# A change to a kernel

A Trainium2 kernel in Tile. Each change is traced through the code before it is run; then its result is given, and at the end why.

## The inputs

From the reference program:

~~~python
D_MODEL = 1024
BATCH = 1
SEQ = 2048
DEPTH = 1
CHUNK = 64
D_MLSTM = D_MODEL // 2
D_POOL = D_MODEL - D_MLSTM
N_HEADS = 4
HEAD_DIM = D_MLSTM // N_HEADS
CONV_WIDTH = 4
POOL_WINDOWS = (2, 4, 8, 16)
N_POOL_GROUPS = len(POOL_WINDOWS)
POOL_GROUP_DIM = D_POOL // N_POOL_GROUPS
N_EXPERT_GROUPS = 4
EXPERTS_PER_GROUP = 8
N_EXPERTS = N_EXPERT_GROUPS * EXPERTS_PER_GROUP
TOP_K = 2
D_EXPERT = D_MODEL // 2
MOE_BLOCK = 128
EPS = 1e-6
COL_U = 0
COL_V = COL_U + D_MLSTM
COL_O = COL_V + D_MLSTM
COL_I = COL_O + D_MLSTM
COL_F = COL_I + N_HEADS
COL_P = COL_F + N_HEADS
IN_COLS = COL_P + D_POOL
kernel_name = "hybrid_mlstm_pool_hmoe_block"
_drawn_inputs = setup_inputs
def setup_inputs(seed: int = 0) -> dict:
    key = jax.random.key(seed)
    ks = jax.random.split(key, 28)
    L = DEPTH
    def nrm(k, shape, scale):
        return jax.random.normal(k, shape, jnp.float32) * scale
    return {
        'x': nrm(ks[0], (BATCH, SEQ, D_MODEL), 1.0),
        'c': nrm(ks[1], (BATCH, D_MODEL), 1.0),
        'ada_w': nrm(ks[2], (L, D_MODEL, 6 * D_MODEL), D_MODEL ** -0.5),
        'ada_b': nrm(ks[3], (L, 6 * D_MODEL), 0.02),
        'norm1_g': 1.0 + nrm(ks[4], (L, D_MODEL), 0.02),
        'w_in': nrm(ks[5], (L, D_MODEL, IN_COLS), D_MODEL ** -0.5),
        'conv_w': nrm(ks[6], (L, CONV_WIDTH, D_MLSTM), CONV_WIDTH ** -0.5),
        'conv_b': nrm(ks[7], (L, D_MLSTM), 0.02),
        'w_q': nrm(ks[8], (L, N_HEADS, HEAD_DIM, HEAD_DIM), HEAD_DIM ** -0.5),
        'w_k': nrm(ks[9], (L, N_HEADS, HEAD_DIM, HEAD_DIM), HEAD_DIM ** -0.5),
        'b_igate': nrm(ks[10], (L, N_HEADS), 0.1),
        'b_fgate': jnp.linspace(3.0, 6.0, N_HEADS, dtype=jnp.float32)[None, :] + nrm(ks[11], (L, N_HEADS), 0.1),
        'mlstm_norm_g': 1.0 + nrm(ks[12], (L, D_MLSTM), 0.02),
        'mlstm_skip': 1.0 + nrm(ks[13], (L, D_MLSTM), 0.1),
        'w_pool': nrm(ks[14], (L, N_POOL_GROUPS, POOL_GROUP_DIM, POOL_GROUP_DIM), POOL_GROUP_DIM ** -0.5),
        'b_pool': nrm(ks[15], (L, D_POOL), 0.02),
        'pool_scale': 1.0 + nrm(ks[16], (L, D_POOL), 0.1),
        'w_out': nrm(ks[17], (L, D_MODEL, D_MODEL), D_MODEL ** -0.5),
        'norm2_g': 1.0 + nrm(ks[18], (L, D_MODEL), 0.02),
        'w_router_group': nrm(ks[19], (L, D_MODEL, N_EXPERT_GROUPS), D_MODEL ** -0.5),
        'b_router_group': nrm(ks[20], (L, N_EXPERT_GROUPS), 0.01),
        'w_router_expert': nrm(ks[21], (L, D_MODEL, N_EXPERTS), D_MODEL ** -0.5),
        'b_router_expert': nrm(ks[22], (L, N_EXPERTS), 0.01),
        'w_expert_gate': nrm(ks[23], (L, N_EXPERTS, D_MODEL, D_EXPERT), D_MODEL ** -0.5),
        'w_expert_up': nrm(ks[24], (L, N_EXPERTS, D_MODEL, D_EXPERT), D_MODEL ** -0.5),
        'w_expert_down': nrm(ks[25], (L, N_EXPERTS, D_EXPERT, D_MODEL), D_EXPERT ** -0.5),
        'final_g': 1.0 + nrm(ks[26], (D_MODEL,), 0.02),
    }
def setup_inputs(seed=0):
    import zlib
    import numpy as np
    out = dict(_drawn_inputs(seed))
    spreads = {}
    factors = {'b_igate': 200.0,
     'mlstm_norm_g': 3.791,
     'b_pool': 3.513,
     'b_router_group': 14.089,
     'b_router_expert': 15.047,
     'final_g': 21.64,
     'norm2_g': 2.682}
    for name, (base, spread) in spreads.items():
        noise = np.random.default_rng([zlib.crc32(name.encode()), seed]).standard_normal(out[name].shape)
        drawn = base * np.exp(spread * noise) if base else spread * noise
        out[name] = jnp.asarray(drawn.astype(out[name].dtype))
    for name, factor in factors.items():
        out[name] = (out[name] * factor).astype(out[name].dtype)
    return out
~~~

## The kernel

This version passes the check below. Parts that the changes do not touch are left out, as marked.

~~~python
from contextlib import ExitStack
import concourse.bass as bass
import concourse.tile as tile
from concourse import mybir
from concourse.bass import ds
from concourse._compat import with_exitstack
F32 = mybir.dt.float32
F32R = mybir.dt.float32r
BF16 = mybir.dt.bfloat16
I32 = mybir.dt.int32
AF = mybir.ActivationFunctionType
OP = mybir.AluOpType
AX = mybir.AxisListType
PSUM = bass.MemoryType.PSUM
DRAM = bass.MemoryType.DRAM
P = 128
T = 2048
D = 1024
DM = 512
NH = 4
DH = 128
EPS = 1e-6
NE = 32
NGR = 4
EPG = 8
DE = 512
KT = D // P
CH = 512
NT = CH // P
NC = T // CH
CAP = T
FAR = 1.0e38
COL_U, COL_V, COL_O, COL_I, COL_P = 0, 512, 1024, 1536, 1544
WINDOWS = (2, 4, 8, 16)
# ... lines 35 to 41 stand in the diff
    return bass.AP(tensor=ap.tensor, offset=ap.offset, ap=[[0, parts], [1, n]])
@with_exitstack
def body(ctx, tc, x, c, ada_w, ada_b, norm1_g, w_in, conv_w, conv_b, w_q, w_k, b_igate, b_fgate,
         mlstm_norm_g, mlstm_skip, w_pool, b_pool, pool_scale, w_out, norm2_g, w_rg, b_rg, w_re, b_re,
         w_eg, w_eu, w_ed, final_g, out):
    nc = tc.nc
    V, S, G, PE, SP = nc.vector, nc.scalar, nc.gpsimd, nc.tensor, nc.sync
    x2 = x.rearrange("b s d -> (b s) d")
    o2 = out.rearrange("b s d -> (b s) d")
    dram = ctx.enter_context(tc.tile_pool(name="dram", bufs=1, space=DRAM))
    acc = dram.tile([T, D], F32, name="acc")
    h2d = dram.tile([T, D], F32, name="h2d")
    table = dram.tile([NE * CAP, 2], F32, name="table")
    const = ctx.enter_context(tc.tile_pool(name="const", bufs=1))
    ident = const.tile([P, P], F32, name="ident")
    V.memset(ident, 1.0)
    G.affine_select(ident, ident, pattern=[[-1, P]], compare_op=OP.is_equal, fill=0.0, base=0, channel_multiplier=1)
# ... lines 59 to 62 left out
    G.iota(base_e, pattern=[[CAP, NE]], base=0, channel_multiplier=0, allow_small_or_imprecise_dtypes=True)
    carry = const.tile([P, NE], F32, name="carry")
    V.memset(carry, 0.0)
    slots = const.tile([P, NB, 2, NE], F32, name="slots")
# ... lines 67 to 72 left out
    rank_at = [0] * NE
    for at, n, first_rank, step in ((slice(0, 2), 2, NE - 1, -1), (slice(2, NE, 2), NE // 2 - 1, NE // 2 - 1, 1),
                                    (slice(NE - 1, NE), 1, 0, 1), (slice(3, NE - 1, 4), NE // 4 - 1, 1, 1),
                                    (slice(5, NE, 4), NE // 4 - 1, NE // 2 - 2, -1)):
        rank_at[at] = [first_rank + step * i for i in range(n)]
        for b in range(NB):
            G.iota(place[:, b, at], pattern=[[step, n]], base=first_rank, channel_multiplier=0,
                   allow_small_or_imprecise_dtypes=True)
    def full_at(q):
# ... lines 82 to 89 stand in the diff
        tok = slots[:, b, 0, cols]
        pin(V.tensor_scalar(gix[b][:, cols], tok, float(T - 1), None, op0=OP.min))
        pin(V.tensor_copy(six[b][:, cols], tok))
    hx = ctx.enter_context(tc.tile_pool(name="hx", bufs=1))
    sel = const.tile([P, 2, NE], F32, name="sel")
# ... lines 95 to 99 left out
    cnt_p = const.tile([1, NE], I32, name="cnt_p")
# ... lines 101 to 105 left out
    def rsqrt(pool, v, shape, name, pin=lambda i: i):
# ... lines 107 to 109 left out
        for _ in range(3):
            pin(V.scalar_tensor_tensor(t, v, -0.5, y, op0=OP.mult, op1=OP.mult))
            pin(V.tensor_tensor(t, t, y, op=OP.mult))
            pin(V.scalar_tensor_tensor(y, t, 1.5, y, op0=OP.add, op1=OP.mult))
        return y
    def split(hi, lo, src, lo_eng=None):
        i = S.activation(hi, src, AF.Copy)
        j = (lo_eng or V).tensor_tensor(lo, src, hi.bitcast(F32), op=OP.subtract)
# ... lines 118 to 124 stand in the diff
            return self.pools[self.of_tag.get(tag, 2)].tile(shape, dtype, name=name, tag=tag, bufs=bufs)
    class Banks:
        pool = None
        def tile(self, shape, dtype, name, tag=None, bufs=1):
            return self.pool.tile(shape, dtype, name=name, tag=tag or name, bufs=bufs) if self.pool else big(shape)
    wb, ps = Tiles(), Banks()
# ... lines 131 to 133 left out
    raws, units, xgs, loads, gathers, scats = {}, {}, {}, [], [], []
    def load(e):
        if e >= NE:
            return
        q = nc.values_load((ids if e > 1 else first_ids)[0:1, e:e + 1], engines=(mybir.EngineType.SP,), min_val=0,
                           max_val=NE - 1)
        eg, eu = (a[ds(q, 1)].rearrange("a p j n -> (a p) j n") for a in (egw, euw))
        ed = edw[ds(q, 1)].rearrange("a p s n -> (a p) s n")
        for m, src in enumerate((eg, eu)):
            for h in range(2):
                raw = hx.tile([P, 4, 512], F32, name="eraw", tag="h", bufs=4)
                loads.append(SP.dma_start(raw, src[:, h * 4:h * 4 + 4, :]))
                raws[e, m, 2 * h], raws[e, m, 2 * h + 1] = raw[:, 0:2, :], raw[:, 2:4, :]
                yield
        for q in range(4):
            raw = hx.tile([P, 1, D], F32, name="eraw", tag="whi" if q < 2 else "wlo", bufs=2)
# ... lines 150 to 156 stand in the diff
        if e >= NE:
# ... lines 158 to 170 stand in the diff
        if e >= NE:
            return
        xg = xgs[e, 1] if b == 2 else hx.tile([P, D], F32, name="xg", tag=f"wraw{b}") if e or b else \
            wb.tile([P, D], F32, name="xg", tag="elo03")
        r = T if e or b else T - CH
        at = bass.IndirectOffsetOnAxis(ap=at_of(gix, gix_0, e, b)[0:n], axis=0)
        gathers.append(keep(G.indirect_dma_start(out=xg[0:n], out_offset=None, in_=h2d[0:r, :], bounds_check=r - 1,
                                                 oob_is_err=False, in_offset=at)))
        xgs[e, b] = xg
    def gather_further(e):
        if e < NE and full_at(e):
            gather(e, 1)
        elif e < NE and half_at(e):
            gather(e, 1, SR)
    def x_t(e, b):
        xg = xgs[e, b]
        n = "" if b == 0 else "i"
        xh = wb.tile([P, KT, P], F32R, name="xh" + n, bufs=1)
        xl = wb.tile([P, KT, P], F32R, name="xl" + n, bufs=1)
        for q in range(2):
            p_ = ps.tile([P, 4, P], F32, name="pxt", tag="pxt", bufs=2)
            for j in range(4):
                PE.transpose(p_[:, j, :], xg[:, q * 4 + j::KT], ident)
            s = slice(q * 4, q * 4 + 4)
            keep(S.activation(xh[:, s, :], p_, AF.Copy))
            keep(V.tensor_tensor(xl[:, s, :], p_, xh[:, s, :].bitcast(F32), op=OP.subtract))
        return xh, xl
    def mm3(out_, ah, al, bh, bl, first, last):
# ... lines 199 to 226 stand in the diff
        def turn(self, h):
            p_ = ps.tile([P, 2, P], F32, name="pat", bufs=1)
            for j in range(2):
                PE.transpose(p_[:, j, :], self.a[:, (2 * h + j) * P:(2 * h + j + 1) * P], ident)
            s = slice(2 * h, 2 * h + 2)
            keep(S.activation(self.ah[:, s, :], p_, AF.Copy))
            keep(V.tensor_tensor(self.al[:, s, :], p_, self.ah[:, s, :].bitcast(F32), op=OP.subtract))
        def down(self, k, hf):
            if hf not in self.py:
                self.py[hf] = ps.tile([P, 512], F32, name=f"py{hf}", bufs=1)
            hi, lo = units[self.e, 2, k]
            cs = slice(hf * 512, hf * 512 + 512)
# ... lines 239 to 245 stand in the diff
        def add(self):
            at = bass.IndirectOffsetOnAxis(ap=at_of(six, six_0, self.e, self.b), axis=0)
            with ExitStack() as order:
                if not (self.e or self.b):
                    order.enter_context(tc.issue_after(scats[-1].ins))
                keep(G.indirect_dma_start(out=acc[:, :], in_=self.y, in_offset=None, bounds_check=T - 1,
                                          oob_is_err=False, out_offset=at, compute_op=OP.add))
    class Half:
        def __init__(self, e, b, at, within):
            self.e, self.b, self.at, self.within = e, b, at, within
            self.xs = wb.tile([P, KT, P], F32R, name="xs", tag="xhi", bufs=1)
            self.y = wb.tile([SR, D], F32, name="ys", tag="xli", bufs=1)
            self.a = self.y[:, 512:1024]
            self.pus, self.py, self.as_ = {}, {}, None
        def turn_x(self, i):
            p_ = ps.tile([P, 4, SR], F32, name="pxs", tag="pxt", bufs=2)
            for j in range(4):
                PE.transpose(p_[:, j, :], xgs[self.e, self.b][0:SR, i * 4 + j::KT], ident[0:SR, 0:SR])
            s = slice(i * 4, i * 4 + 4)
            keep(S.activation(self.xs[:, s, 0:SR], p_, AF.Copy))
            keep(V.tensor_tensor(self.xs[:, s, SR:P], p_, self.xs[:, s, 0:SR].bitcast(F32), op=OP.subtract))
        def mm2(self, out_, a, bh, bl, first, last):
            PE.matmul(out_, a, bh, start=first, stop=False)
            PE.matmul(out_, a, bl, start=False, stop=last)
        def added(self, out_, p_):
            keep(S.activation(out_, p_[SR:P, :], AF.Copy))
            keep(V.tensor_tensor(out_, p_[0:SR, :], out_, op=OP.add))
        def gate(self):
            self.pg = ps.tile([P, DE], F32, name="pgs", tag="py0", bufs=1)
            for k in range(KT):
                hi, lo = units[self.e, 0, k // 2]
                self.mm2(self.pg, self.xs[:, k, :], hi[:, k % 2, :], lo[:, k % 2, :], k == 0, k == KT - 1)
        def silu(self):
            for h in range(2):
                cs = slice(h * 256, h * 256 + 256)
                self.added(self.a[:, cs], self.pg[:, cs])
            for h in range(2):
                cs = slice(h * 256, h * 256 + 256)
                keep(S.activation(self.a[:, cs], self.a[:, cs], AF.Silu))
        def up(self, h, k0=0, k1=KT):
            if k0 == 0:
                self.pus[h] = ps.tile([P, 256], F32, name="pu", bufs=2)
            cs = slice(h * 256, h * 256 + 256)
            for k in range(k0, k1):
                hi, lo = units[self.e, 1, k // 2]
                self.mm2(self.pus[h], self.xs[:, k, :], hi[:, k % 2, cs], lo[:, k % 2, cs], k == 0, k == KT - 1)
        def gated(self, h):
            cs = slice(h * 256, h * 256 + 256)
            t_ = self.y[:, cs]
            self.added(t_, self.pus[h])
            keep(V.tensor_tensor(self.a[:, cs], self.a[:, cs], t_, op=OP.mult))
        def turn(self, h):
            if self.as_ is None:
                self.as_ = wb.tile([P, 4, P], F32R, name="ahl", tag="ah", bufs=1) if self.within else \
                    hx.tile([P, 4, P], F32R, name="ahl", tag="wraw1")
            p_ = ps.tile([P, 2, SR], F32, name="pas", tag="pat", bufs=1)
            for j in range(2):
                PE.transpose(p_[:, j, :], self.a[:, (2 * h + j) * P:(2 * h + j + 1) * P], ident[0:SR, 0:SR])
            s = slice(2 * h, 2 * h + 2)
            keep(S.activation(self.as_[:, s, 0:SR], p_, AF.Copy))
            keep(V.tensor_tensor(self.as_[:, s, SR:P], p_, self.as_[:, s, 0:SR].bitcast(F32), op=OP.subtract))
        def down(self, k, hf):
            if hf not in self.py:
                self.py[hf] = ps.tile([P, 512], F32, name="pys", tag=f"py{hf}", bufs=1)
            hi, lo = units[self.e, 2, k]
            cs = slice(hf * 512, hf * 512 + 512)
            self.mm2(self.py[hf], self.as_[:, k, :], hi[:, 0, cs], lo[:, 0, cs], k == 0, k == 3)
        def weigh(self, hf):
            cs = slice(hf * 512, hf * 512 + 512)
            self.added(self.y[:, cs], self.py[hf])
            keep(V.scalar_tensor_tensor(self.y[:, cs], self.y[:, cs], gts[self.b][0:SR, self.e:self.e + 1],
                                        gate_f[0:SR, cs], op0=OP.mult, op1=OP.mult))
        def add(self):
            keep(G.indirect_dma_start(out=acc[:, :], in_=self.y, in_offset=None, bounds_check=T - 1, oob_is_err=False,
                                      out_offset=bass.IndirectOffsetOnAxis(ap=self.at[0:SR, self.e:self.e + 1], axis=0),
                                      compute_op=OP.add))
# ... lines 322 to 327 stand in the diff
        A.gated(0)
        after("up0")
        A.up(1, 0, KT // 2)
        A.turn(0)
        A.up(1, KT // 2, KT)
        A.gated(1)
        after("up1")
        for hf in range(2):
            A.down(0, hf)
        A.turn(1)
        after("turn")
        for hf in range(2):
            A.down(1, hf)
        after("down")
        for k in (2, 3):
            for hf in range(2):
                A.down(k, hf)
        for hf in range(2):
            A.weigh(hf)
        if e < NE - 1:
            A.add()
        return A.y
    def half_core(e, b, after=lambda m: None):
        H = Half(e, b, six[b], True)
        for i in range(2):
            H.turn_x(i)
        H.gate()
        after("silu")
        H.silu()
        H.up(0)
        H.gated(0)
        after("up0")
        H.up(1, 0, KT // 2)
        H.turn(0)
        H.up(1, KT // 2, KT)
        H.gated(1)
        after("up1")
        H.down(0, 0)
        H.down(1, 0)
        H.turn(1)
        H.down(0, 1)
        H.down(1, 1)
        after("turn")
        for hf in range(2):
            for k in (2, 3):
                H.down(k, hf)
            H.weigh(hf)
        after("down")
        if e < NE - 1:
            H.add()
# ... lines 378 to 384 stand in the diff
        after("gate")
        A.gate(KT // 2, KT)
        A.silu()
        H.gate()
        after("silu")
        A.up(0)
        A.gated(0)
        H.silu()
        A.up(1, 0, KT // 2)
        A.turn(0)
        A.up(1, KT // 2, KT)
        A.gated(1)
        after("up0")
        H.up(0, 0, KT // 2)
# ... lines 399 to 407 stand in the diff
        A.weigh(0)
        after("turn")
        for k in range(2):
            A.down(k, 1)
        H.turn(1)
        for k in (2, 3):
            A.down(k, 1)
        A.weigh(1)
        A.add()
        after("down")
        for hf in range(2):
            for k in range(4):
                H.down(k, hf)
            H.weigh(hf)
        H.add()
    lst = const.tile([1, 2 * NE + 1], I32, name="llist")
    def late_blocks(lp):
        nb = lp.tile([1, NE], F32, name="lnb")
        inc = lp.tile([1, NE], F32, name="linc")
        one = lp.tile([1, NE], F32, name="lone")
        jj = lp.tile([1, NE], F32, name="ljj")
# ... lines 429 to 435 stand in the diff
                if half_at(q) == half_at(r[0]) and full_at(q) == full_at(r[0]) and (len(r) == 1 or q - r[-1] == r[1] - r[0]):
                    r.append(q)
                    break
            else:
                runs.append([q])
# ... lines 441 to 445 left out
        for b in range(1, CAP // P):
            for r, at in runs if b < NB else [(None, slice(0, NE))]:
                if r and b == 1 and full_at(r[0]):
                    continue
                least = P + SR if r and b == 1 and half_at(r[0]) else b * P
                keep(V.scalar_tensor_tensor(nb[:, at], cnts[0:1, at], float(least), nb[:, at], op0=OP.is_gt, op1=OP.add))
                yield
        keep(V.tensor_tensor_scan(inc, one, nb, 0.0, op0=OP.mult, op1=OP.add))
        yield
        end, before = slice(NE - 1, NE), slice(NE - 2, NE - 1)
        keep(V.tensor_scalar(ej[:, 0:1], inc[:, end], 0.0, None, op0=OP.is_gt))
        yield
        for b in range(NB):
            keep(V.scalar_tensor_tensor(nb[:, end], cnts[0:1, end], float(b * P), nb[:, end], op0=OP.is_gt, op1=OP.add))
            yield
        keep(V.scalar_tensor_tensor(inc[:, end], nb[:, end], ej[:, 0:1], inc[:, before], op0=OP.mult, op1=OP.add))
        yield
        keep(V.tensor_scalar(jj, base_e[0:1, :], 1.0 / CAP, None, op0=OP.mult))
# ... lines 464 to 466 left out
        keep(V.tensor_reduce(ej, le, axis=AX.X, op=OP.add))
# ... lines 468 to 472 left out
        for r, at in runs:
# ... lines 474 to 477 left out
        keep(V.tensor_tensor(nb, nb, one, op=OP.add))
# ... lines 479 to 488 left out
        keep(V.tensor_reduce(jj, le, axis=AX.X, op=OP.add))
        yield
        keep(V.tensor_tensor(bj, bj, jj, op=OP.subtract))
# ... lines 492 to 499 left out
    lt = actx_l.enter_context(tc.tile_pool(name="lt", bufs=2, side="right"))
    small = actx_l.enter_context(tc.tile_pool(name="small", bufs=2, side="right"))
    psa = actx_l.enter_context(tc.tile_pool(name="ps", bufs=4, space=PSUM))
# ... lines 503 to 507 left out
    with ExitStack() as actx:
        wl = actx.enter_context(tc.tile_pool(name="wl", bufs=1, side="right"))
        actx_e = ctx.enter_context(ExitStack())
        wk = actx_e.enter_context(tc.tile_pool(name="wk", bufs=2))
        ca = actx_e.enter_context(tc.tile_pool(name="ca", bufs=1))
        def x1_tile(name, t):
            return (lt if t % NT > 1 else wl).tile([P, D], F32, name=name, tag="x1", bufs=2)
# ... lines 515 to 624 left out
        raw_q, unit_q, again = [], [], []
# ... lines 626 to 640 left out
        def prepare():
            raw, left = raw_q.pop(0)
            if -8 <= left < -4:
                hi = wb.tile(list(raw.shape), F32R, name="whi", tag=f"ehi1{left + 8}")
                lo = wb.tile(list(raw.shape), F32R, name="wlo", tag=f"elo1{left + 8}")
            else:
                hi = hx.tile(list(raw.shape), F32R, name="whi", tag="whi", bufs=2)
                lo = hx.tile(list(raw.shape), F32R, name="wlo", tag="wlo", bufs=2)
# ... lines 649 to 677 left out
        def in_v(ch, vh, ifc):
            w = 264 if vh == 0 else 256
            pb = [big([P, w]) for _ in range(NT)]
            for kh in range(2):
                hi, lo = next_unit()
# ... lines 683 to 693 left out
        def in_w(evac):
            pb = [big([P, CH]) for _ in range(2)]
            for kh in range(2):
                hi, lo = next_unit()
# ... lines 698 to 714 left out
        def out_w(ch, hf, tiles, ss, need_y, kept):
            cs = slice(hf * 512, hf * 512 + 512)
# ... lines 717 to 719 left out
            for n, kk in enumerate((2, 3, 0, 1)):
                if n == 2:
                    need_y()
                hi, lo = kept.pop(0) if kept else next_unit()
# ... lines 724 to 741 left out
            for t in tiles:
# ... lines 743 to 747 left out
                    x1s[ch, t] = x1_tile("x1", t)
                x1 = x1s[ch, t]
# ... lines 750 to 770 left out
            def parts(j, hf):
                hh, hl = hhs[j // HK][:, j % HK, :], hls[j // HK][:, j % HK, :]
                if ch:
                    V.tensor_copy(hh, hf)
                    V.tensor_tensor(hl, hf, hh.bitcast(F32), op=OP.subtract)
                else:
                    b = B1[:, j:j + 1]
                    first(V.tensor_scalar(hh, hf, b, None, op0=OP.add))
                    first(V.scalar_tensor_tensor(hl, hf, b, hh.bitcast(F32), op0=OP.add, op1=OP.subtract))
# ... lines 780 to 1168 left out
            e0 = small.tile([P, 2], F32, name="e0", bufs=1)
# ... lines 1170 to 1234 left out
        def rank():
            t_ = lt.tile([NE, 4 + NB, NE], F32, name="key", tag="t2k", bufs=2)
# ... lines 1237 to 1301 left out
        for _ in range(KT):
            next(a1)
        for _ in range(3):
            next(b1)
        for _ in a1:
            pass
        for _ in range(KT):
            next(h0)
        for _ in range(KT - 3):
# ... lines 1311 to 1317 left out
        for _ in b1:
            pass
        for _ in range(HK):
            next(h0)
        ahead(2)
        for _ in h0:
# ... lines 1324 to 1326 left out
        for w in (w_q, w_k):
            t_ = lt.tile([P, NH, DH], F32, name="wqk", tag="t2k", bufs=2)
# ... lines 1329 to 1332 left out
        for w in wqk:
# ... lines 1334 to 1336 left out
            t_ = wk.tile([P, NH, P], F32, name="wqkt", tag="t2k2", bufs=2)
# ... lines 1338 to 1354 left out
        first(V.tensor_tensor(bps, bp, pscl, op=OP.mult))
# ... lines 1356 to 1365 left out
        G.affine_select(pen, pen, pattern=[[1, P]], compare_op=OP.is_ge, fill=1.0e30, base=0, channel_multiplier=-1)
        upper = lt.tile([P, P], BF16, name="upper", bufs=1)
        V.memset(upper, 1.0)
        G.affine_select(upper, upper, pattern=[[1, P]], compare_op=OP.is_gt, fill=0.0, base=0, channel_multiplier=-1)
# ... lines 1370 to 1374 left out
        G.iota(i128, pattern=[[1, P]], base=0, channel_multiplier=0, allow_small_or_imprecise_dtypes=True)
        i32m = i128[:, 0:NE]
        iott = lt.tile([P, T // P], F32, name="iott", bufs=1)
        G.iota(iott, pattern=[[P, T // P]], base=0, channel_multiplier=1, allow_small_or_imprecise_dtypes=True)
# ... lines 1379 to 1390 left out
        for ch in range(NC):
# ... lines 1392 to 1435 left out
            def need_y():
# ... lines 1437 to 1442 left out
                if ch == NC - 1:
                    actx_e.close()
                    wb.pools[0] = mctx.enter_context(tc.tile_pool(name="w0", reuse_waits="tile", bufs=1))
# ... lines 1446 to 1457 left out
            if ch == NC - 1:
                for _ in first_load:
                    pass
                for m in range(2):
                    split_w(0, m)
                for _ in range(4):
                    next(second_load)
# ... lines 1465 to 1468 left out
        gather(0, 1)
        with tc.issue_after(gathers[-1].ins):
            for _ in last_scatter[0]:
                pass
        fetch_slots()
    with mctx:
        wb.pools[1] = mctx.enter_context(tc.tile_pool(name="w1", reuse_waits="tile", bufs=1))
        x0 = x_t(0, 0)
        split_w(0, 2)
        for _ in second_load:
            pass
        with tc.issue_after(last_logits[0].ins):
            core(0, 0, x0)
        actx_l.close()
        cm = wb.pools[2] = mctx.enter_context(tc.tile_pool(name="cm", reuse_waits="tile", bufs=1, side="right"))
        ps.pool = mctx.enter_context(tc.tile_pool(name="psm", reuse_waits="tile", bufs=2, space=PSUM))
        late = late_blocks(cm)
        dyn = slice(1, NE)
        def turn_slots():
            tb = of_order["tb"]
            tp = ps.tile([P, 2, NB * NE], F32, name="ptb", tag="pat", bufs=1)
# ... lines 1490 to 1493 left out
            tp = of_order["tp"].rearrange("p v (b e) -> p b v e", b=NB)
            keep(V.tensor_copy(slots[:, :, :, dyn], tp[:, :, :, dyn]))
            indices(0, dyn, keep)
        six_h = cm.tile([P, NE], I32, name="six_h")
# ... lines 1498 to 1504 stand in the diff
        def fetch_rows(t_):
            r = len(rows_) * P
            SP.dma_start(t_, acc[r:r + P, :])
            rows_.append(t_)
        def squares(xs, name="ssf"):
            ss = cm.tile([P, len(xs)], F32, name=name, bufs=2)
            for i, x_ in enumerate(xs):
                jf = hx.tile([P, D], BF16, name="jf", tag="wraw0")
# ... lines 1513 to 1527 left out
        def norm_rows(*tiles, eng=V):
            for j in tiles:
                scaled(rows_[j], roots_of[j // 4 * 4], j % 4, eng)
                SP.dma_start(o2[j * P:(j + 1) * P, :], rows_[j])
# ... lines 1532 to 1539 stand in the diff
            keep(G.indirect_dma_start(out=x_, out_offset=None, in_=acc[:, :], bounds_check=T - 1, oob_is_err=False,
                                      in_offset=bass.IndirectOffsetOnAxis(ap=gix[b][:, q:q + 1], axis=0)))
        def add_again(b):
            keep(V.tensor_tensor(again[b], again[b], last_y[b], op=OP.add))
        def store_again(b):
            q = NE - 1
            return keep(G.indirect_dma_start(out=o2, out_offset=bass.IndirectOffsetOnAxis(ap=six[b][:, q:q + 1], axis=0),
# ... lines 1547 to 1559 stand in the diff
                        fetch_rows(hx.tile([P, D], F32, name="xf", tag=tag, bufs=2))
                for i in range(2):
                    room_again(i)
                    fetch_again(i)
            elif (b, m) == (0, "down"):
                norm_squares(0)
            elif (b, m) == (0, "end"):
                norm_roots(0)
# ... lines 1568 to 1573 stand in the diff
                norm_rows(5, eng=G)
                norm_rows(4)
            elif (b, m) == (1, "up1"):
                norm_rows(6)
                norm_rows(7, eng=G)
            elif (b, m) == (1, "turn"):
                add_again(0)
                norm_squares(12)
            elif (b, m) == (1, "down"):
# ... lines 1583 to 1619 stand in the diff
                    gather(1, 0)
                elif e == 0 and m == "up0":
                    place_further()
                if e == NE - 4 and m == "silu":
                    for _ in late:
# ... lines 1625 to 1690 stand in the diff
        fetch_again(2)
        lds, (cnt,) = nc.values_load_multi_w_load_instructions(cnt_p[0:1, NE - 1:NE], min_val=0, max_val=CAP,
                                                               bass_reorder=False)
        for i in lds:
            if i.ins.engine != mybir.EngineType.SP:
                keep(i)
        firsts = []
        def rest(m):
            if m == "silu":
                again[3] = squares([again[i] for i in range(2)], "ssa")
                norm_roots(12)
                norm_rows(8, 10)
                norm_rows(13, 15, eng=G)
            elif m == "up0":
                again[3] = roots(again[3], 2, "rsa")
            elif m == "up1":
                norm_rows(12)
            elif m == "turn":
                norm_rows(14)
                for i in range(2):
                    scaled(again[i], again[3], i, (V, G)[i])
            elif m == "down":
                stored = [store_again(b) for b in range(2)]
                tc.declare_no_dep(stored[1].ins, stored[0].ins, reason="an expert has a token once")
                firsts.extend(stored)
        with tc.If(cnt > 2 * P) as much:
            with tc.If(cnt > 2 * P + SR) as more:
                y = core(NE - 1, 2, x_t(NE - 1, 2), rest)
                keep(V.tensor_tensor(again[2], again[2], y, op=OP.add))
            with more.Else():
                y = half_core(NE - 1, 2, rest)
                keep(V.tensor_tensor(again[2][0:SR], again[2][0:SR], y, op=OP.add))
            scaled(again[2], roots(squares([again[2]], "ssc"), 1, "rsc"), 0)
# ... lines 1724 to 1729 left out
        for _ in late:
            pass
    n_late = nc.values_load(lst[0:1, 2 * NE:2 * NE + 1], min_val=0, max_val=NE)
    with tc.If(n_late > 0):
        with ExitStack() as lctx:
            lb = lctx.enter_context(tc.tile_pool(name="lb", bufs=1))
            lw = lctx.enter_context(tc.tile_pool(name="lw", bufs=2))
            ps = lctx.enter_context(tc.tile_pool(name="psl", bufs=1, space=PSUM))
# ... lines 1738 to 1743 left out
            with tc.For_i(0, n_late, 1) as j:
                qv = nc.values_load(lst[0:1, ds(j, 1)], engines=(mybir.EngineType.SP,), min_val=0, max_val=NE - 1)
                ev = nc.values_load(ids[0:1, ds(qv, 1)], engines=(mybir.EngineType.SP,), min_val=0, max_val=NE - 1)
                bv = nc.values_load(lst[0:1, ds(j + NE, 1)], engines=(mybir.EngineType.SP,), min_val=0,
                                    max_val=CAP // P - 1)
# ... lines 1749 to 1759 left out
                xh = lb.tile([P, KT, P], F32R, name="lxh")
                xl = lb.tile([P, KT, P], F32R, name="lxl")
# ... lines 1762 to 1768 left out
                def part(src, k, n):
                    raw = lw.tile([P, 1, 512], F32, name="lraw")
                    SP.dma_start(raw, src[ds(ev, 1), :, k * 512:(k + 1) * 512].rearrange("a p n -> p a n"))
                    hi = lw.tile([P, 512], F32R, name="lhi")
                    lo = lw.tile([P, 512], F32R, name="llo")
# ... lines 1774 to 1776 left out
                for m, src in enumerate((wgr, wur)):
                    for k in range(KT):
                        hi, lo = part(src, k, 512)
# ... lines 1780 to 1788 left out
                ah = lb.tile([P, 4, P], F32R, name="lah")
                al = lb.tile([P, 4, P], F32R, name="lal")
# ... lines 1791 to 1793 left out
                for hf in range(2):
                    cs = slice(hf * 512, hf * 512 + 512)
                    py = ps.tile([P, 512], F32, name="lpy")
                    for k in range(4):
                        hi, lo = part(wdr, 2 * k + hf, 512)
# ... lines 1799 to 1805 left out
        with ExitStack() as fctx:
            fp = fctx.enter_context(tc.tile_pool(name="fp", reuse_waits="tile", bufs=3))
# ... lines 1808 to 1811 left out
                xt_ = fp.tile([P, n, D], F32, name="xf", bufs=4)
# ... lines 1813 to 1827 left out
def kernel(**inputs):
# ... lines 1829 to 1835 left out
    for name in _INS:
        a = _np.ascontiguousarray(inputs[name])
        arrays[f"in_{name}_dram"] = a
        args.append(nc.dram_tensor(f"in_{name}_dram", a.shape, _mybir.dt.from_np(a.dtype), kind="ExternalInput").ap())
    for i, (shape, dtype) in enumerate(_OUTS):
        dt = _mybir.dt.from_np(_np.dtype(dtype))
        args.append(nc.dram_tensor(f"out_{i}_dram", shape, dt, kind="ExternalOutput").ap())
# ... lines 1843 to 1846 left out
~~~

## The check

Each version is built for the chip and then run in the instruction-level simulator with its race detector on. The run must end, and the outputs must be finite and agree with the reference within bounds. A version can fail by a data race, a semaphore race, a deadlock, NaN or inf, wrong values, a read of memory that it has not written, or a refusal by the build. The simulator fills memory that was never written with NaN and refuses most reads of bytes that still belong to an earlier tile. Tile gives a tile its slot at its first write; tiles of one tag take their slots in the order in which the code first writes them, while other ready work may be reordered; a deadlock over slots is found when the kernel is built. The race detector takes semaphore waits and drains, with what follows from them, as order. Queue order serves between TensorE's matmuls and transposes, except in the row-tile case below; on another engine it does not order a compute instruction's write after an earlier compute instruction's read, whatever the distance. It also counts as data races, when nothing orders them, two engines on one PSUM bank and 32-partition quadrant, reads included; two matmuls from different row tiles of one tiling mode into one bank and quadrant; and two Pool instructions in which different Q7 cores both read or both write the same 16 partitions, the cores being counted from each operand's start partition. A wait on an engine's compute instruction covers its earlier compute instructions. Most reads of SBUF or PSUM bytes last written under another tensor's name are refused, padding included.

## Change 1, to the kernel above

~~~diff
--- before.py
+++ after.py
@@ -35,7 +35,7 @@
 HALO = 15
 NB = 3
 SR = P // 2
-N_FULL, N_HALF, OPEN_HALF, OPEN_NONE = 4, 9, 6, 16
+N_FULL, N_HALF = 4, 9
 def bc(ap, shape):
     return ap.to_broadcast(shape)
 def row_ap(ap, n, parts=P):
@@ -82,8 +82,6 @@
         return q == 0 or rank_at[q] < N_FULL
     def half_at(q):
         return N_FULL <= rank_at[q] < N_FULL + N_HALF
-    def open_at(q):
-        return q != NE - 1 and (rank_at[q] < OPEN_HALF or N_FULL + N_HALF <= rank_at[q] < OPEN_NONE or q == 0)
     ecol = const.tile([P, 1], F32, name="ecol")
     G.iota(ecol, pattern=[[0, 1]], base=0, channel_multiplier=1, allow_small_or_imprecise_dtypes=True)
     def indices(b, cols, pin=lambda i: i):
@@ -118,7 +116,7 @@
         return i, j
     class Tiles:
         pools = {}
-        of_tag = {f"{a}{b}": 0 for a in ("ehi", "elo") for b in ("00_0", "01_0", "02", "03", "10", "11", "12", "13")}
+        of_tag = {f"{a}{m}{q}": 0 for a in ("ehi", "elo") for m in range(2) for q in range(4)}
         of_tag.update({t: 1 for t in ("xh", "xl", "act", "ah", "al", *(f"{a}2{q}" for a in ("ehi", "elo") for q in range(4)))})
         def tile(self, shape, dtype, name, tag=None, bufs=1):
             tag = tag or name
@@ -150,7 +148,7 @@
             loads.append(SP.dma_start(raw, ed[:, q:q + 1, :]))
             raws[e, 2, q] = raw
             yield
-    on_pool = {False: ((1, 1), (2, 1), (2, 3)), True: ((0, 1), (0, 3), (1, 1), (1, 3), (2, 1), (2, 3))}
+    on_pool = ((0, 1), (0, 3), (1, 1), (1, 3), (2, 1), (2, 3))
     def keep(i):
         return tc.keep_in_program_order(i) if ps.pool else i
     def split_w(e, m, qs=range(4)):
@@ -158,13 +156,21 @@
             return
         n, w = (2, 512) if m < 2 else (1, 1024)
         for q in qs:
-            n_ = f"{m}{q}_{e % 2}" if m == 0 and q < 2 else f"{m}{q}"
-            hi = wb.tile([P, n, w], F32R, name="ehi", tag="ehi" + n_)
-            lo = wb.tile([P, n, w], F32R, name="elo", tag="elo" + n_)
-            i, j = split(hi, lo, raws[e, m, q], G if (m, q) in on_pool[e == 0] else V)
+            hi = wb.tile([P, n, w], F32R, name="ehi", tag=f"ehi{m}{q}")
+            lo = wb.tile([P, n, w], F32R, name="elo", tag=f"elo{m}{q}")
+            i, j = split(hi, lo, raws[e, m, q], G if e == 0 and (m, q) in on_pool else V)
             keep(i)
             keep(j)
             units[e, m, q] = hi, lo
+    def coming(e0):
+        further = (part for e in range(e0 + 1, NE) for part in load(e))
+        for e in range(e0, NE):
+            for m in range(3):
+                for q in range(4):
+                    split_w(e, m, (q,))
+                    if m == 2 or q % 2:
+                        next(further, None)
+                    yield
     def at_of(tiles, tile_0, e, b):
         return tiles[b][:, e:e + 1] if e or b else tile_0
     def gather(e, b, n=P):
@@ -199,28 +205,36 @@
         PE.matmul(out_, ah, bh, start=first, stop=False)
         PE.matmul(out_, ah, bl, start=False, stop=False)
         PE.matmul(out_, al, bh, start=False, stop=last)
+    def mm_all(out_, xh, xl, parts, k0, k1):
+        for k in range(k0, k1):
+            hi = parts(k)[0]
+            PE.matmul(out_, xh[:, k, :], hi, start=k == 0, stop=False)
+            PE.matmul(out_, xl[:, k, :], hi, start=False, stop=False)
+        for k in range(k0, k1):
+            PE.matmul(out_, xh[:, k, :], parts(k)[1], start=False, stop=k == KT - 1)
     class Block:
-        def __init__(self, e, b, x):
-            self.e, self.b, (self.xh, self.xl) = e, b, x
-            self.pg = ps.tile([P, DE], F32, name="pg", bufs=1)
-            self.a = wb.tile([P, DE], F32, name="act", bufs=1)
-            self.ah = wb.tile([P, 4, P], F32R, name="ah", bufs=1)
-            self.al = wb.tile([P, 4, P], F32R, name="al", bufs=1)
+        def __init__(self, e, b, x, beside=False):
+            self.e, self.b, self.x = e, b, x
+            self.n = "i" if beside else ""
+            self.pg = None
+            self.a = wb.tile([P, DE], F32, name="act", tag="act" + self.n)
+            self.ah = wb.tile([P, 4, P], F32R, name="ah", tag="ah" + self.n)
+            self.al = wb.tile([P, 4, P], F32R, name="al", tag="al" + self.n)
             self.pus, self.py, self.y = {}, {}, None
+        def turn_x(self, i):
+            if i == 0:
+                self.x = x_t(self.e, self.b)
         def gate(self, k0=0, k1=KT):
-            for k in range(k0, k1):
-                hi, lo = units[self.e, 0, k // 2]
-                mm3(self.pg, self.xh[:, k, :], self.xl[:, k, :], hi[:, k % 2, :], lo[:, k % 2, :], k == 0, k == KT - 1)
+            if k0 == 0:
+                self.pg = ps.tile([P, DE], F32, name="pg", tag="py0" if self.n else "pg", bufs=1)
+            mm_all(self.pg, *self.x, lambda k: [t_[:, k % 2, :] for t_ in units[self.e, 0, k // 2]], k0, k1)
         def silu(self):
             keep(S.activation(self.a, self.pg, AF.Silu))
         def up(self, h, k0=0, k1=KT):
             if k0 == 0:
                 self.pus[h] = ps.tile([P, 256], F32, name="pu", bufs=2)
             cs = slice(h * 256, h * 256 + 256)
-            for k in range(k0, k1):
-                hi, lo = units[self.e, 1, k // 2]
-                mm3(self.pus[h], self.xh[:, k, :], self.xl[:, k, :], hi[:, k % 2, cs], lo[:, k % 2, cs], k == 0,
-                    k == KT - 1)
+            mm_all(self.pus[h], *self.x, lambda k: [t_[:, k % 2, cs] for t_ in units[self.e, 1, k // 2]], k0, k1)
         def gated(self, h):
             cs = slice(h * 256, h * 256 + 256)
             keep(V.tensor_tensor(self.a[:, cs], self.a[:, cs], self.pus[h], op=OP.mult))
@@ -239,7 +253,7 @@
             mm3(self.py[hf], self.ah[:, k, :], self.al[:, k, :], hi[:, 0, cs], lo[:, 0, cs], k == 0, k == 3)
         def weigh(self, hf):
             if self.y is None:
-                self.y = wb.tile([P, D], F32, name="y", tag="y" if self.e or self.b else "xh")
+                self.y = wb.tile([P, D], F32, name="y", tag="y" + self.n if self.e or self.b else "xh")
             cs = slice(hf * 512, hf * 512 + 512)
             keep(V.scalar_tensor_tensor(self.y[:, cs], self.py[hf], at_of(gts, slot_0[:, 1:2], self.e, self.b),
                                         gate_f[:, cs], op0=OP.mult, op1=OP.mult))
@@ -322,6 +336,7 @@
     def core(e, b, x, after=lambda m: None):
         A = Block(e, b, x)
         A.gate()
+        after("gate")
         A.silu()
         after("silu")
         A.up(0)
@@ -378,7 +393,7 @@
         return H.y
     def joint_core(e, x, after):
         A = Block(e, 0, x)
-        H = Half(e, 1, six_h, False)
+        H = Block(e, 1, None, True) if full_at(e) else Half(e, 1, six_h, False)
         A.gate(0, KT // 2)
         for i in range(2):
             H.turn_x(i)
@@ -399,9 +414,10 @@
         A.turn(1)
         H.up(0, KT // 2, KT)
         H.gated(0)
+        after("up1")
         H.up(1)
         H.gated(1)
-        after("up1")
+        after("up")
         for k in range(4):
             A.down(k, 0)
         H.turn(0)
@@ -429,7 +445,7 @@
         le = lp.tile([1, NE, NE], F32, name="lle")
         ej = lp.tile([1, NE], F32, name="lej")
         keep = tc.keep_in_program_order
-        shut = [q for q in range(NE - 1) if not open_at(q)]
+        shut = list(range(NE - 1))
         runs = []
         for q in shut:
             for r in runs:
@@ -1498,7 +1514,7 @@
         def place_further():
             for b in range(1, NB):
                 indices(b, dyn, keep)
-            lim = wb.tile([P, NE], F32, name="lim", tag="ehi01_1")
+            lim = wb.tile([P, NE], F32, name="lim")
             keep(V.tensor_scalar(lim[:, dyn], cnts[:, dyn], float(P + SR), 2.0 * T, op0=OP.is_gt, op1=OP.mult))
             keep(V.tensor_tensor(six_h[:, dyn], lim[:, dyn], slots[:, 1, 0, dyn], op=OP.add))
         fg, rows_ = [], []
@@ -1532,8 +1548,7 @@
         sums_of, roots_of = {}, {}
         again, last_y = {}, []
         def room_again(b):
-            tag, n = (("xh", 1), ("xl", 1), ("ehi00_0", 1))[b]
-            again[b] = wb.tile([P, D], F32, name="xa", tag=tag, bufs=n)
+            again[b] = wb.tile([P, D], F32, name="xa", tag=("xh", "xl", "ehi01")[b])
         def fetch_again(b):
             q = NE - 1
             x_ = again[b]
@@ -1547,13 +1562,12 @@
                                              in_=again[b], in_offset=None, bounds_check=T - 1, oob_is_err=False))
         def last_hook(b, m):
             if (b, m) == (0, "silu"):
-                for q in range(2):
-                    for part in ("ehi", "elo"):
-                        fetch_rows(wb.tile([P, D], F32, name="xf", tag=f"{part}0{q}_0"))
                 for _ in range(4):
                     t_ = hx.tile([P, 2, D], F32, name="xf", tag="h", bufs=4)
                     for i in range(2):
                         fetch_rows(t_[:, i, :])
+                for tag in ("yi", "xf"):
+                    fetch_rows(wb.tile([P, D], F32, name="xf", tag=tag))
             elif (b, m) == (0, "up1"):
                 for tag in ("whi", "wlo"):
                     for _ in range(2):
@@ -1568,6 +1582,8 @@
                 norm_rows(0, 1, 2, 3)
                 norm_squares(4)
             elif (b, m) == (1, "silu"):
+                for part in ("ehi", "elo"):
+                    fetch_rows(wb.tile([P, D], F32, name="xf", tag=part + "00"))
                 norm_squares(8)
             elif (b, m) == (1, "up0"):
                 norm_roots(4)
@@ -1583,37 +1599,34 @@
                 norm_roots(8)
                 norm_rows(9, 11, eng=G)
         x1 = [x_t(0, 1)]
-        gather(0, 2)
+        feed = coming(1)
+        def take(n):
+            for _ in range(n):
+                next(feed, None)
         for e in range(NE):
-            if e:
-                split_w(e, 0, (2, 3))
-                if not open_at(e):
-                    gather_further(e + 1)
-                if not half_at(e):
-                    split_w(e, 1, (1, 0, 2, 3))
-            for _ in load(e + 1) if e else ():
-                pass
             nxt = []
-            def own(m, e=e):
+            last = e == NE - 1
+            def between(m, e=e, nxt=nxt, last=last):
                 if m == "gate":
-                    split_w(e, 1, (1, 0, 2, 3))
+                    take(2 if e else 0)
+                elif last:
+                    pass
                 elif m == "silu":
-                    split_w(e, 2, (0, 1))
+                    take(2)
                 elif m == "up0":
-                    split_w(e, 2, (3, 2) if half_at(e) else (2,))
-                elif m == "up1" and not half_at(e):
-                    split_w(e, 2, (3,))
-            def following(m, e=e, nxt=nxt):
-                if m == "up1":
-                    split_w(e + 1, 0, (0,))
+                    take(2 if e and (full_at(e) or half_at(e)) else 1)
+                elif m == "up1" and not (e and (full_at(e) or half_at(e))):
+                    take(2)
+                elif m == "up":
+                    take(1)
                 elif m == "turn":
-                    if e + 1 < NE:
-                        nxt.append(x_t(e + 1, 0))
+                    take(1)
+                    nxt.append(x_t(e + 1, 0))
                     gather(e + 2, 0)
                     for _ in range(2 if e else 0):
                         next(late, None)
                 elif m == "down":
-                    split_w(e + 1, 0, (1,))
+                    take(2)
                 if e == 0 and m == "silu":
                     turn_slots()
                     place_slots()
@@ -1625,66 +1638,28 @@
                         pass
                     fg.append(cm.tile([P, D], F32, name="fg", tag="lle"))
                     SP.dma_start(fg[0], row_ap(final_g, D))
-                if e == NE - 1:
-                    last_hook(1, m)
-            def both(m, own=own, following=following):
-                own(m)
-                following(m)
+            if e:
+                take(2)
+                gather_further(e + 1)
             if e == 0:
-                core(0, 1, x1[0], following)
-            elif full_at(e):
+                core(0, 1, x1[0], between)
+                gather_further(1)
+            elif last:
                 x1 = []
-                def first_then(m, own=own, e=e, x1=x1):
-                    own(m)
+                def first_then(m, e=e, x1=x1, between=between):
+                    between(m)
                     if m == "turn":
                         x1.append(x_t(e, 1))
-                    if m == "down":
+                    elif m == "down":
                         gather(e, 2)
-                    if e == NE - 1:
-                        last_hook(0, m)
+                    last_hook(0, m)
                 last_y[:] = [core(e, 0, x0, first_then)]
-                if e == NE - 1:
-                    last_hook(0, "end")
-                last_y.append(core(e, 1, x1[0], following))
-            elif half_at(e):
-                joint_core(e, x0, both)
+                last_hook(0, "end")
+                last_y.append(core(e, 1, x1[0], lambda m: last_hook(1, m)))
+            elif full_at(e) or half_at(e):
+                joint_core(e, x0, between)
             else:
-                core(e, 0, x0, both)
-            if open_at(e):
-                with ExitStack() as after_loads:
-                    after_loads.enter_context(tc.issue_after(loads[-1].ins))
-                    lds, (cnt,) = nc.values_load_multi_w_load_instructions(
-                        cnt_p[0:1, e:e + 1], min_val=0, max_val=CAP, bass_reorder=False)
-                for i in lds:
-                    if i.ins.engine != mybir.EngineType.SP:
-                        keep(i)
-                def third(e=e):
-                    if not full_at(e):
-                        gather(e, 2)
-                    with tc.If(cnt > 2 * P + SR) as more:
-                        core(e, 2, x_t(e, 2))
-                    with more.Else():
-                        half_core(e, 2)
-                def second_and_third(e=e):
-                    core(e, 1, x_t(e, 1))
-                    with tc.If(cnt > 2 * P):
-                        third()
-                if full_at(e):
-                    with tc.If(cnt > 2 * P):
-                        third()
-                elif half_at(e):
-                    with tc.If(cnt > P + SR):
-                        gather(e, 1)
-                        second_and_third()
-                else:
-                    with tc.If(cnt > P):
-                        gather(e, 1)
-                        with tc.If(cnt > P + SR) as more:
-                            second_and_third()
-                        with more.Else():
-                            half_core(e, 1)
-            if open_at(e):
-                gather_further(e + 1)
+                core(e, 0, x0, between)
             x0 = nxt[0] if nxt else None
         add_again(1)
         room_again(2)
~~~

### Trace

1. Hunks in order.
 - `OPEN_HALF`, `OPEN_NONE` and `open_at` go.
 - `of_tag` loses the `_0` suffix: 16 tags `ehi00`..`elo13` in pool 0.
 - `on_pool` becomes one tuple, used for expert 0 only.
 - `split_w` uses tag `ehi{m}{q}` for every expert. `coming` feeds splits and loads.
 - `mm_all` reorders matmuls. `Block` gets `beside`, tags `acti`, `ahi`, `ali`, `yi`, and a gate bank `py0`.
 - `core` calls `after("gate")`. `joint_core` takes a full second block and a hook `"up"`.
 - `shut` covers experts 0 to 30.
 - `lim`, `room_again` and the row fetches of `last_hook` change tags.
 - The main loop uses `take` and drops the `If` blocks per expert.

2. `mm_all`: does the accumulation hold? For `gate(0, 4)` the first matmul is k=0 with `start=True`; the rest, including the `parts(k)[1]` loop, do not start. `gate(4, 8)` never starts, and only k=7 in the second loop stops. All three products are present: xh·hi, xl·hi, xh·lo. The Trainium skill says a matmul without `first_mm` adds where the bit is set, so one start per bank suffices. Closed.

3. Feed count: is each split behind the last read of the former expert's unit? Expert 0: 0 (gate), 2, 1, 2, 1, 2 = 8 units, ending at (1,1,3).
 - e=1 (plain): top 2 gives (1,2,0..1); gate 2 gives (1,2,2..3); silu 2 gives (2,0,0..1); up0 1; up1 2 reaches (2,1,0); turn 1; down 2 reaches (2,1,3). Sum 12.
 - A joint expert: 2 + 2 + 2 + 2 + 0 + 1 + 1 + 2 = 12, with (e+1,1,0) taken at `"up"`, after `H.up(1)`, and (e+1,0,0) after `H.gate()`.
 - e=31: top 2 and gate 2 finish (31,2,3).
 Within the loop the single buffers are read before their turn comes.

4. Loads: `coming` calls `next(further)` at q=1, 3 for m=0, 1 and at each m=2 unit, which is 8 per expert; `load` yields 8 parts. Expert 1 comes from `second_load`, and `further` starts with expert 2. The raw of a slot is split before the next load takes it. The lines that write `ids` are left out.

5. Joint neighbours: `gather_further(e + 1)` now runs at the top of iteration e and writes tag `wraw1`, which has one slot. Can joint expert e still need it? By `rank_at`, even q from 2 to 30 has ranks 15 to 29. Ranks 1 to 7 lie at q = 3, 7, ..., 27, and ranks 14 down to 8 at q = 5, 9, ..., 29; q=31 has rank 0. Full: 0, 3, 7, 11, 31. Half: 13, 15, 17, 19, 21, 23, 25, 27, 29. No two joint experts are adjacent, so `wraw1` is free at each gather.

6. PSUM in the full joint: `H.pg` takes `py0`, and `H.silu()` reads it before `A.down(k, 0)` opens its `py0`. H's own `py0` follows `A.weigh(0)`. Tags: pg, pu×2, pat, py0, py1, pxt×2 = 8 banks. No growth.

7. Space: the old `ehi00_1`, `elo00_1`, `ehi01_1`, `elo01_1` fell to pool 2, 4 × 4 KiB. New there: `acti`, `ahi`, `ali` at 2 KiB each, `yi` 4 KiB, `xf` 4 KiB and `lim` 128 bytes: 14 KiB and a little. The pool shrinks.

8. Late blocks: with `shut` covering 31 experts, is the list too short? The sum of (ceil(cnt/128) − 1) stays below 4096/128 = 32, and the last expert's own blocks add at most one more, so at most 32 entries fit. A half expert with more than P + SR tokens has `six_h` pushed out of bounds by `lim`, and its block 1 is counted with `least = P + SR`. Consistent; lines 474 to 488 are left out.

9. Last expert, rows: 8 rows in `h`, then `yi` and `xf` (rows 8, 9), 4 in `whi`/`wlo` (10 to 13), then rows 14, 15 at (1, "silu") in `ehi00` and `elo00`. `norm_squares(12)` at (1, "turn") comes after the fetch. But who owns `ehi00` and `elo00` then? They hold `units[31, 0, 0]`, split at e=30 under the shared tag `ehi00`.

10. Are the gate units of expert 31 dead at (1, "silu")? `core(e, 0, ...)` and `core(e, 1, ...)` have finished their `A.gate()`. After the loop, though, under `tc.If(cnt > 2 * P)`, stand `core(NE - 1, 2, x_t(NE - 1, 2), rest)` and `half_core(NE - 1, 2, rest)`. Both call `gate()`, which reads `units[self.e, 0, k // 2]` with e=31 for k=0..7, hence the `ehi00`, `elo00`, `ehi01` and `elo01` tiles of expert 31. Formerly expert 31, being odd, had tags `ehi00_1` and `ehi01_1`, while the fetched rows 0 to 3 and `again[2]` took `_0` tags. That separation is gone.

11. The same for `room_again(2)`: its tag is now `"ehi01"`, and `fetch_again(2)` writes it before the `If`, while `units[31, 0, 1]` is read inside the `If`.

12. Follow the slots. Each tag has bufs=1. A tile's slot is released only after all its accessors, and the PE matmuls in the `If` are accessors of the `ehi00` tile. The `fetch_rows` DMA for row 14 is the first write of the new `ehi00` tile, so it must wait for those matmuls. The matmuls stand in an `If` scheduled as one unit, whose body in `rest` scales rows 13, 15 and 14, and `again[2]`. Row 14 therefore needs the DMA, the DMA needs the slot, and the slot needs the `If` body that holds row 14's reader. Independently, `again[2]` is read inside that `If` and fetched before it into a slot that the same `If` must free. Both are cycles. Whether the branch is taken at run time does not matter: its accesses are traced at build.

13. Weighing: sums, banks, feed order and late list close. The two slot cycles on `ehi00`/`elo00` and `ehi01` do not depend on a schedule, and they are met when the slots are assigned, before any simulation. The forecast is a deadlock over slots found by the build. A read of replaced bytes would be the second-best reading, if the builder let the newer tile in early.

Verdict before the run: it deadlocks (chance of passing: 4 in 100).

### Result

The version deadlocked.

~~~text
DeadlockException: Deadlock detected!
Tile xa_17320 (needed by I-17323, InstDMACopy from kernel.py::1555) is waiting for a slot of tag 'ehi01' of pool 'w0' (bufs=1); all of that tag's slots are held by ehi_16770.
Tile xf_17163 (needed by I-17164, InstDMACopy from kernel.py::1523) is waiting for a slot of tag 'ehi00' of pool 'w0' (bufs=1); all of that tag's slots are held by ehi_16766.
Tile xf_17165 (needed by I-17166, InstDMACopy from kernel.py::1523) is waiting for a slot of tag 'elo00' of pool 'w0' (bufs=1); all of that tag's slots are held by elo_16767.
If the tiles on a line above must be live at the same time, raise bufs= for their tag or give some of them another tag.
  line 1818, in kernel: with _tile.TileContext(nc) as tc:
~~~

## Trying a fix

Steps 10 to 12 found this: `xf_17163` and `xf_17165` are rows 14 and 15, waiting on expert 31's `ehi_16766` and `elo_16767`; `xa_17320` is `again[2]`, waiting on `ehi_16770`. The repair needs dead slots: tag `h`, whose rows 0 to 3 are stored at `(0, "end")`.

~~~diff
--- before.py
+++ after.py
@@ -1549,5 +1549,6 @@
         again, last_y = {}, []
         def room_again(b):
-            again[b] = wb.tile([P, D], F32, name="xa", tag=("xh", "xl", "ehi01")[b])
+            again[b] = hx.tile([P, D], F32, name="xa", tag="h", bufs=4) if b == 2 else \
+                wb.tile([P, D], F32, name="xa", tag=("xh", "xl")[b])
         def fetch_again(b):
             q = NE - 1
@@ -1583,6 +1584,7 @@
                 norm_squares(4)
             elif (b, m) == (1, "silu"):
-                for part in ("ehi", "elo"):
-                    fetch_rows(wb.tile([P, D], F32, name="xf", tag=part + "00"))
+                t_ = hx.tile([P, 2, D], F32, name="xf", tag="h", bufs=4)
+                for i in range(2):
+                    fetch_rows(t_[:, i, :])
                 norm_squares(8)
             elif (b, m) == (1, "up0"):
~~~

Rows 14 and 15 share the slot left by rows 0 and 1; `again[2]` takes that of rows 2 and 3. Both were stored at `(0, "end")`, so neither wait leads into the `If`. Expert 31's gate units keep their slots, and no pool grows. What the deadlock could hide remains: loads of expert 2 that now read `ids` during expert 0, and the late list over 31 experts, both resting partly on left-out lines. A pass is likelier than not. Chance of passing: 72 in 100.

The patched version passed the check.

The run confirms that moving the tiles to tag `"h"` breaks all three waits, and that neither risk in the forecast failed the check; it was not run on a chip. Which of the four `"h"` slots each tile took is not printed, but rows 0 to 7 are all stored by hooks that come before the `If`. It does not prove either edit alone, nor show that the late list had entries. The patch cures the fault and keeps the shared gate tags. In return, the fetches of rows 14 and 15 wait for the stores of rows fetched earlier into tag `"h"`.

## Why change 1 failed

The rule, shown by the message and Tile's slot handling, is that a tag with one slot passes to its next tile only after the last accessor of its holder, also when that accessor stands in a later `tc.If`. Before the change `_{e % 2}` protected these lines: expert 31 had `ehi00_1`, `elo00_1` and `ehi01_1`, while rows 0 to 3 and `again[2]` took `_0` tags.

On a chip. The build stops while the instructions are being ordered, so no program exists and nothing reaches a chip.

The trace in hindsight. Steps 9 to 12 decided it, and the message lists exactly the three tags, `ehi00`, `elo00` and `ehi01`, that steps 9 and 11 give to the borrowing tiles. The alternative of step 13, a read of replaced bytes, is ruled out by the result.

Step 12 slips in one place: `rest` scales rows 13, 14 and 15 but not `again[2]`, which the `If` body adds to and scales itself after `core` or `half_core`. The cycle is the same.

These counts, on which the slot cycles do not rest, hold when recounted: 8 units for expert 0, 12 for a plain or joint expert, 8 load parts, 8 banks, 16 KiB given up against 14 KiB and 128 bytes, at most 32 late entries.

Step 4 rested on left-out lines for `second_load` and `ids`, and step 8 on left-out lines of the late list. The failing version never ran them. The patched version passed with them unchanged, which tests them only for the inputs of the check.

To carry over. When a change lets a tile borrow a tag, for instance by merging alternating tags, list the tiles that can hold all of the tag's slots at that point. Check that for at least one of them neither an accessor nor a `tc.If` in which an accessor stands has to wait for the borrowing tile.
